# A change to a kernel

A Trainium2 kernel in Tile. Each change is traced through the code before it is run; then its result is given, and at the end why.

## The inputs

From the reference program:

~~~python
D_MODEL = 2048
BATCH = 1
SEQ = 512
DEPTH = 1
D_HGRN = D_MODEL // 2
HGRN_HEAD_DIM = 128
HGRN_HEADS = D_HGRN // HGRN_HEAD_DIM
D_POOL = D_MODEL - D_HGRN
POOL_WINDOWS = (2, 4, 8, 16)
POOL_GROUPS = len(POOL_WINDOWS)
POOL_GROUP_DIM = D_POOL // POOL_GROUPS
D_MIX = D_HGRN + D_POOL
D_IN = 4 * D_HGRN + D_POOL
D_FF = ((8 * D_MODEL // 3 + 255) // 256) * 256
CONV_WIDTH = 3
CHUNK = 64
N_MOD = 6
EPS = 1e-6
kernel_name = 'hymba_style_hgrn2_pool_hybrid'
_drawn_inputs = setup_inputs
def setup_inputs(seed: int = 0):
    key = jax.random.key(seed)
    ks = jax.random.split(key, 17)
    f32 = jnp.float32
    def nrm(k, shape, scale):
        return jax.random.normal(k, shape, f32) * scale
    def gain(k, shape):
        return 1.0 + 0.02 * jax.random.normal(k, shape, f32)
    return {
        'x': nrm(ks[0], (BATCH, SEQ, D_MODEL), 1.0),
        'c': nrm(ks[1], (BATCH, D_MODEL), 1.0),
        'ada_w': nrm(ks[2], (DEPTH, D_MODEL, N_MOD * D_MODEL), 0.5 * D_MODEL ** -0.5),
        'ada_b': nrm(ks[3], (DEPTH, N_MOD * D_MODEL), 0.01),
        'mix_norm_g': gain(ks[4], (DEPTH, D_MODEL)),
        'w_in': nrm(ks[5], (DEPTH, D_MODEL, D_IN), D_MODEL ** -0.5),
        'hgrn_lower_bounds': nrm(ks[6], (DEPTH, D_HGRN), 0.1),
        'hgrn_norm_g': gain(ks[7], (DEPTH, HGRN_HEAD_DIM)),
        'pool_w': nrm(ks[8], (DEPTH, POOL_GROUPS, POOL_GROUP_DIM, POOL_GROUP_DIM), POOL_GROUP_DIM ** -0.5),
        'pool_scale': gain(ks[9], (DEPTH, D_POOL)),
        'w_out': nrm(ks[10], (DEPTH, D_MIX, D_MODEL), D_MIX ** -0.5),
        'ffn_norm_g': gain(ks[11], (DEPTH, D_MODEL)),
        'w_up': nrm(ks[12], (DEPTH, D_MODEL, 2 * D_FF), D_MODEL ** -0.5),
        'conv_w': nrm(ks[13], (DEPTH, CONV_WIDTH, D_FF), CONV_WIDTH ** -0.5),
        'conv_b': nrm(ks[14], (DEPTH, D_FF), 0.01),
        'w_down': nrm(ks[15], (DEPTH, D_FF, D_MODEL), D_FF ** -0.5),
        'final_norm_g': gain(ks[16], (D_MODEL,)),
    }
def setup_inputs(seed=0):
    import zlib
    import numpy as np
    out = dict(_drawn_inputs(seed))
    spreads = {}
    factors = {'ada_b': 4.686,
     'mix_norm_g': 8.0,
     'hgrn_norm_g': 28.116,
     'pool_scale': 24.282,
     'ffn_norm_g': 23.299,
     'conv_b': 64.0,
     'final_norm_g': 8.374}
    for name, (base, spread) in spreads.items():
        noise = np.random.default_rng([zlib.crc32(name.encode()), seed]).standard_normal(out[name].shape)
        drawn = base * np.exp(spread * noise) if base else spread * noise
        out[name] = jnp.asarray(drawn.astype(out[name].dtype))
    for name, factor in factors.items():
        out[name] = (out[name] * factor).astype(out[name].dtype)
    return out
~~~

## The kernel

This version passes the check below. Parts that the changes do not touch are left out, as marked.

~~~python
from contextlib import ExitStack
from functools import partial
import concourse.bass as bass
import concourse.tile as tile
from concourse import mybir
from concourse._compat import with_exitstack
F32 = mybir.dt.float32
F32R = mybir.dt.float32r
U8 = mybir.dt.uint8
AF = mybir.ActivationFunctionType
ALU = mybir.AluOpType
P = 128
T = 512
KT = 16
NH = 8
NCH = T // P
NJ = 44
NP0 = 3
SD = (7, 7, 6)
JD = (4,)
NSP = sum(SD)
NDS = 16 * sum(JD[:-1]) // 8
EPS = 1e-6
LEVELS = (1, 2, 4, 8, 16, 32, 64)
MASKED = (1, 2, 4, 8, 16)
U = 1024
BORD = list(range(16))
PLU = ((16, 16), (19, 19), (16, 16), (16, 48), (16, 16), (13, 13), (16, 16))
C_G1, C_AB, C_G2, C_FG = 0, 16, 112, 128
C_LB, C_NG, C_PS, C_CW, C_CB = 144, 152, 153, 161, 293
C_ID, C_IC, C_N = 337, 465, 481
@with_exitstack
def trunk_kernel(ctx: ExitStack, tc: tile.TileContext, x, c, ada, w_in, w_qft, pool_w, w_out, w_up, w_ds, w_dn, cst, msk, out):
    nc = tc.nc
    V, A, G, E = nc.vector, nc.scalar, nc.gpsimd, nc.tensor
    cp = ctx.enter_context(tc.tile_pool(name="cp", bufs=1))
    sp = ctx.enter_context(tc.tile_pool(name="sp", bufs=1))
    tp = ctx.enter_context(tc.tile_pool(name="tp", bufs=73))
    rp = ctx.enter_context(tc.tile_pool(name="rp", bufs=9))
    wp = ctx.enter_context(tc.tile_pool(name="wp", bufs=3))
    dp = ctx.enter_context(tc.tile_pool(name="dp", bufs=2, space=bass.MemoryType.DRAM))
    pm = ctx.enter_context(tc.tile_pool(name="pm", bufs=4, space=bass.MemoryType.PSUM))
    ph = ctx.enter_context(tc.tile_pool(name="ph", bufs=4, space=bass.MemoryType.PSUM))
    def tt(dt=F32, n=T):
        return tp.tile([P, T], dt, tag="t", name="t")[:, :n]
    def th():
        return sp.tile([P, 256], F32, tag="th", bufs=6, name="th")
    def mm_ps():
        return pm.tile([P, T], F32, tag="mm", name="mm")
    def sm_ps():
        return ph.tile([P, T], F32, tag="sm", name="sm")
    cs = cp.tile([P, C_N], F32, name="cs")
    mk = cp.tile([P, len(MASKED) * 256], U8, name="mk")
    ident = cs[:, C_ID:C_ID + P]
    eps = cp.tile([P, 1], F32, name="eps")
    V.memset(eps, EPS)
    ones_m = cp.tile([P, P], F32, name="ones_m")
    V.memset(ones_m, 1.0 / (P * KT))
    ones_h = cp.tile([P, P], F32, name="ones_h")
    V.memset(ones_h, 1.0 / (P * P))
    ca = [rp.tile([P, U], F32, tag="raw", name="ca") for _ in range(2)]
    for i in range(2):
        nc.sync.dma_start(ca[i], c[:, i * U:(i + 1) * U].partition_broadcast(P))
    for i in range(2):
        A.activation(ca[i], ca[i], AF.Silu)
    lbt = cp.tile([P, NH], F32, name="lbt")
    oml = cp.tile([P, NH], F32, name="oml")
    lp = cp.tile([P, NH], F32, name="lp")
    lr = cp.tile([P, NH], F32, name="lr")
    lraw = cs[:, C_LB:C_LB + NH]
    def exp_ln_table():
        tc.keep_in_program_order(A.preload_act_table_set("natural_log_exp_and_others"))
    exp_ln_table()
    mods = [cp.tile([P, KT], F32, name=f"mod{i}") for i in range(6)]
    def gemv_load(src):
        rs = [rp.tile([P, U], F32, tag="raw", name="raw") for _ in range(2)]
        for i, r in enumerate(rs):
            nc.sync.dma_start(r, src[:, i * U:(i + 1) * U])
        return rs
    def gemv(src, vec, rs=None):
        a = sp.tile([P, 2], F32, tag="acc", bufs=4, name="acc")
        for i, r in enumerate(rs or gemv_load(src)):
            V.scalar_tensor_tensor(out=r, in0=r, scalar=1.0, in1=vec[i], op0=ALU.mult, op1=ALU.mult,
                                   accum_out=a[:, i:i + 1])
        return a
    def ada_tile(m, k, rows=None):
        a = gemv(ada[m * KT + k], ca, rows and rows.pop(k))
        if (m, k) == (1, 0):
            nc.sync.dma_start(cs, cst)
        b = cs[:, C_AB + m * KT + k:C_AB + m * KT + k + 1]
        V.scalar_tensor_tensor(out=mods[m][:, k:k + 1], in0=a[:, 0:1], scalar=a[:, 1:2], in1=b,
                               op0=ALU.add, op1=ALU.add)
    def split_weights(r, n, place=(0, 0)):
        w = wp.tile([P, 2 * U + P], F32R, tag="w", name="w")
        a, b = place
        b += 64 * (b < a)
        h, l = w[:, a:a + n], w[:, U + b:U + b + n]
        A.copy(h, r)
        V.tensor_tensor(l, r, h.bitcast(F32), op=ALU.subtract)
        return h, l
    class Stream:
        def __init__(self, aps, ahead, prep):
            self.aps, self.ahead, self.prep = aps, ahead, prep
            self.raw, self.hl, self.nr, self.np, self.i = {}, {}, 0, 0, -1
        def load(self, upto):
            while self.nr < len(self.aps) and self.nr <= upto:
                r = rp.tile([P, U], F32, tag="raw", name="raw")
                nc.sync.dma_start(r, self.aps[self.nr])
                self.raw[self.nr] = r
                self.nr += 1
        def get(self):
            self.i += 1
            n = (self.i + self.prep) // 2
            self.load(n + self.ahead)
            while self.np < len(self.aps) and self.np <= n:
                self.hl[self.np] = split_weights(self.raw.pop(self.np), U)
                self.np += 1
            u, half = divmod(self.i, 2)
            h, l = self.hl[u] if half == 0 else self.hl.pop(u)
            sl = slice(half * T, (half + 1) * T)
            return h[:, sl], l[:, sl]
    def mm3(o, wH, wL, mH, mL, start, stop):
        E.matmul(o, wH, mH, start=start, stop=False)
        E.matmul(o, wH, mL, start=False, stop=False)
        E.matmul(o, wL, mH, start=False, stop=stop)
    def rstd_of(ps, n=T):
        r = tt(n=n)
        A.activation(r, ps, AF.Ln, bias=eps)
        A.activation(r, r, AF.Exp, scale=-0.5)
        return r
    def hl_tiles():
        return (tp.tile([P, T], F32R, tag="t", name="hh"), tp.tile([P, T], F32R, tag="t", name="hl"))
    def split_scaled(src, sc):
        h, l = hl_tiles()
        A.activation(h, src, AF.Copy, scale=sc)
        V.scalar_tensor_tensor(out=l, in0=src, scalar=sc, in1=h.bitcast(F32), op0=ALU.mult, op1=ALU.subtract)
        return h, l
    def split_shifted(src, sh):
        h, l = hl_tiles()
        A.activation(h, src, AF.Identity, bias=sh)
        V.scalar_tensor_tensor(out=l, in0=src, scalar=sh, in1=h.bitcast(F32), op0=ALU.add, op1=ALU.subtract)
        return h, l
    def split(src, pool=False):
        h, l = hl_tiles()
        A.copy(h, src)
        (G if pool else V).tensor_tensor(l, src, h.bitcast(F32), op=ALU.subtract)
        return h, l
    def sumsq(ssa, k, t, eng):
        if k == 0:
            A.activation(ssa, t, AF.Square)
        else:
            s = tt(n=t.shape[-1])
            A.activation(s, t, AF.Square)
            eng.tensor_tensor(ssa, ssa, s, op=ALU.add)
    units = [w_in[i] for i in range(80)] + [w_out[2 * f + i] for i in range(2) for f in range(KT)]
    units += [w_up[j, q] for j in range(NP0) for q in range(4)]
    st = Stream(units, ahead=0, prep=2)
    accs = [mm_ps() for _ in range(4)] + [sm_ps() for _ in range(4)]
    xs, hs = [], []
    ssa = tt()
    a1 = cp.tile([P, KT], F32, name="a1")
    for k in range(KT):
        ada_tile(1, k)
        xt = tt()
        nc.sync.dma_start(xt, x[k])
        V.scalar_tensor_tensor(out=a1[:, k:k + 1], in0=mods[1][:, k:k + 1], scalar=1.0, in1=cs[:, C_G1 + k:C_G1 + k + 1],
                               op0=ALU.add, op1=ALU.mult)
        sumsq(ssa, k, xt, V)
        xs.append(xt)
        hs.append(split_scaled(xt, a1[:, k:k + 1]))
        for f in range(8):
            if f % 4 == 0:
                wH, wL = st.get()
            sl = slice((f % 4) * P, (f % 4 + 1) * P)
            mm3(accs[f], wH[:, sl], wL[:, sl], hs[k][0], hs[k][1], k == 0, k == KT - 1)
    st.ahead, st.prep = 1, 3
    mf = tt(n=len(MASKED) * 64)
    nc.sync.dma_start(mf, msk)
    for i in range(len(MASKED)):
        G.tensor_copy(mk[:, i * 256:(i + 1) * 256].rearrange("p (n c) -> p n c", n=NCH),
                      mf[:, i * 64:(i + 1) * 64].unsqueeze(1).broadcast_to([P, NCH, 64]))
    V.tensor_tensor(lp, lraw, lraw, op=ALU.subtract)
    A.activation(lp, lp, AF.Exp)
    V.reciprocal(lr, lp)
    V.tensor_tensor(lp, lp, lr, op=ALU.mult)
    V.tensor_tensor(lbt, lp, lp, op=ALU.subtract)
# ... lines 187 to 205 left out
    biases = cp.tile([P, KT + 2 * NP0], F32, name="biases")
    ngs = cp.tile([P, 1], F32, name="ngs")
    V.tensor_scalar(ngs, cs[:, C_NG:C_NG + 1], float(P) ** -0.5, None, ALU.mult)
    def log_sig(z):
        a = tt()
        A.activation(a, z, AF.Abs)
        A.activation(a, a, AF.Exp, scale=-1.0)
        A.activation(a, a, AF.Ln, bias=1.0)
        V.scalar_tensor_tensor(out=a, in0=z, scalar=0.0, in1=a, op0=ALU.min, op1=ALU.subtract)
        return a
    def silu_batch(items):
        for z, b in items:
            tc.keep_in_program_order(A.activation(z, z, AF.Silu, bias=b))
        exp_ln_table()
    def bias_col(f):
        b = BORD.index(f)
        return biases[:, b:b + 1]
    def biased(f):
        z = raw_z.pop(f)
        if f < KT:
            V.tensor_scalar(z, z, bias_col(f), None, ALU.add)
        return z
    def zi(hd, f):
        return 2 * hd + f + (hd >= 4) * 8
    def have(hd, f):
        i = zi(hd, f)
        return nbias[0] > BORD.index(i) if i < KT else i in raw_z
    def fin_q(hd):
        if hd % 2 == 0:
            items = []
            for i in range(2):
                f = zi(hd + i, 0)
                qs[hd + i] = raw_z.pop(f)
                items.append((qs[hd + i], bias_col(f) if f < KT else 0.0))
            silu_batch(items)
        A.activation(qs[hd], qs[hd], AF.Copy, scale=oml[:, hd:hd + 1])
    def fin_f(hd):
        z = biased(zi(hd, 1))
        m = log_sig(z)
        r = tt()
        V.tensor_tensor(r, m, z, op=ALU.subtract)
        kk = tt()
        A.activation(kk, r, AF.Exp)
        A.activation(z, z, AF.Exp, scale=-1.0)
        A.activation(z, z, AF.Ln, scale=lbt[:, hd:hd + 1], bias=1.0)
        V.tensor_tensor(m, m, z, op=ALU.add)
        ks[hd], lfs[hd], rs[hd] = kk, m, r
    def chunks(t):
        return t.rearrange("p (n t) -> p n t", n=NCH)
    def hgrn(hd):
# ... lines 256 to 263 left out
        X = {}
        sls = [slice(n * P, (n + 1) * P) for n in range(NCH)]
        def vw(t, h):
            return t.rearrange("p (b u h) -> p b u h", u=2, h=h)
        def cw(t, h):
            return t[:, :256].rearrange("p (b h) -> p b h", h=h)
        def diag_pe():
            X["d"] = d = sm_ps()
            for sl in sls:
                E.matmul(d[:, sl], kk[:, sl], q[:, sl], start=True, stop=True)
        def diag_cp():
            X["sc"] = sc = tt()
            V.tensor_tensor(chunks(sc), chunks(X.pop("d")), ident.unsqueeze(1).broadcast_to([P, NCH, P]), op=ALU.mult)
# ... lines 277 to 280 left out
            def ends(u):
                return cv[:, :, u, h - 1:h].broadcast_to([P, nb, h])
# ... lines 283 to 307 left out
        def lev_cp(li):
            h = LEVELS[li]
            s, sc = X.pop(("s", li)), X["sc"]
            if h in MASKED:
                V.copy_predicated(vw(sc, h)[:, :, 1, :], cw(mk[:, li * 256:(li + 1) * 256], h), cw(s, h))
            else:
                w = 2 * h
                for b in range(P // w):
                    src = s[b * w:b * w + h, :256].rearrange("p (n b h) -> p n b h", n=NCH, h=h)[:, :, b, :]
                    A.copy(chunks(sc[b * w:b * w + h])[:, :, b * w + h:b * w + w], src)
        def fin_vec():
            ce = chunks(c_)
            X["el"] = el = sp.tile([P, NCH], F32, tag="el", bufs=4, name="el")
            A.activation(el, ce[:, :, P - 1], AF.Exp)
            X["kd"] = r_
            A.activation(r_, r_, AF.Exp)
            A.activation(c_, c_, AF.Exp)
            V.tensor_tensor(q, q, c_, op=ALU.mult)
        def kt_pe():
            kd = X.pop("kd")
            X["kp"] = kp = sm_ps()
            for n in range(NCH - 1):
                E.transpose(kp[:, sls[n]], kd[:, sls[n]], ident)
        def kt_cp():
            X["kT"] = kT = tt()
            A.copy(kT[:, :3 * P], X.pop("kp")[:, :3 * P])
        def s_pe():
            kT, v = X.pop("kT"), vs[hd // 4]
            X["dS"] = dS = sm_ps()
            for n in range(NCH - 1):
                E.matmul(dS[:, sls[n]], kT[:, sls[n]], v[n][:, f0:f0 + P], start=True, stop=True)
        def s_cp():
            dS, el = X.pop("dS"), X.pop("el")
            X["S"] = S = tt()
            A.copy(S[:, sls[0]], dS[:, sls[0]])
            for n in range(1, NCH - 1):
                V.scalar_tensor_tensor(out=S[:, sls[n]], in0=S[:, sls[n - 1]], scalar=el[:, n:n + 1], in1=dS[:, sls[n]],
                                       op0=ALU.mult, op1=ALU.add)
        def o_pe():
            S, sc, v = X.pop("S"), X.pop("sc"), vs[hd // 4]
            X["o"] = o = sm_ps()
            for n in range(NCH):
                E.matmul(o[:, sls[n]], v[n][:, f0:f0 + P], sc[:, sls[n]], start=True, stop=n == 0)
                if n:
                    E.matmul(o[:, sls[n]], S[:, sls[n - 1]], q[:, sls[n]], start=False, stop=True)
        def o_cp():
            o = X.pop("o")
            X["sq"] = sq = tt()
            A.activation(sq, o, AF.Square)
            X["y"] = y = tt()
            A.activation(y, o, AF.Copy, scale=ngs)
        def n_pe():
            X["n"] = nrm = sm_ps()
            E.matmul(nrm, ones_h, X.pop("sq"), start=True, stop=True)
        def n_cp():
            y = X.pop("y")
            V.tensor_tensor(y, y, rstd_of(X.pop("n")), op=ALU.mult)
            ys[hd] = y
        def nop():
            pass
# ... lines 368 to 383 left out
    def fin_u(ui):
# ... lines 385 to 397 left out
        hd_ = sp.tile([P, 16], F32, tag="uh", bufs=2, name="uh")
        V.tensor_tensor(hd_[:, :w - 1], p[:, :w - 1], cs[:, C_IC:C_IC + w - 1], op=ALU.mult)
        V.scalar_tensor_tensor(out=p, in0=p, scalar=1.0 / w, in1=b, op0=ALU.mult, op1=ALU.subtract)
# ... lines 401 to 403 left out
        V.tensor_tensor(l, p, h.bitcast(F32), op=ALU.subtract)
        pooled[ui] = (h, l)
        yield
    POOLW = (2, 4, 8, 16)
    def pool_all():
        for gi in range(4):
# ... lines 410 to 413 left out
            r = rp.tile([P, U], F32, tag="raw", name="raw")
# ... lines 415 to 436 left out
    def pump(n=1):
        for _ in range(n):
            i = 0
            while i < len(bg):
                r = next(bg[i], None)
                if r is None:
                    bg.pop(i)
                elif r:
                    i += 1
                else:
                    break
    pq = []
    def pump_pool():
        while pq:
            try:
                next(pq[0])
                break
            except StopIteration:
                pq.pop(0)
    def bcast_vec(m):
        ps = sm_ps()
        E.transpose(ps[:KT, :P], m, ident)
        row = sp.tile([KT, P], F32, tag="row", bufs=2, name="row")
        A.copy(row, ps[:KT, :P])
        d = dp.tile([KT, P], F32, tag="dv", name="dv")
# ... lines 462 to 464 left out
        for i in range(2):
            r = rp.tile([P, U], F32, tag="raw", name="sb")
# ... lines 467 to 469 left out
    def bias_all():
        sb = bcast_vec(mods[0])
        yield
        for f in range(KT):
            a = gemv(w_qft[f], sb)
            V.tensor_tensor(biases[:, f:f + 1], a[:, 0:1], a[:, 1:2], op=ALU.add)
            nbias[0] += 1
            yield
    def std_tile(srcs, o, side=None):
        n = len(srcs)
        for k in range(n):
            if k % 4 == 0:
                wH, wL = st.get()
            sl = slice((k % 4) * P, (k % 4 + 1) * P)
            mm3(o, wH[:, sl], wL[:, sl], srcs[k][0], srcs[k][1], k == 0, k == n - 1)
            if side is not None and k % 4 == 3:
                side()
    adaq = [(0, k) for k in range(KT)]
    def mk_side(pumps=0.0, adas=0.0, bgs=0.0, pools=0.0):
        acc = [0.0, 0.0, 0.0, 0.0]
        def f():
            for i, (r, fn) in enumerate(((pumps, pump), (adas, ada_next), (bgs, lambda: next(bgen, None)), (pools, pump_pool))):
                acc[i] += r
                while acc[i] >= 1:
                    acc[i] -= 1
                    fn()
        return f
    def ada_next():
        if adaq:
            ada_tile(*adaq.pop(0))
    def x_scale():
        for k in range(KT):
            V.scalar_tensor_tensor(out=xs[k], in0=xs[k], scalar=a1[:, k:k + 1], in1=rb0, op0=ALU.mult, op1=ALU.mult)
            yield
# ... lines 504 to 506 left out
    def resplit1():
        for k in range(len(hs_new), len(hs_new) + 4):
            hs_new.append(split_shifted(xs[k], mods[0][:, k:k + 1]))
# ... lines 510 to 516 left out
        V.tensor_tensor(z, o, rb0, op=ALU.mult)
# ... lines 518 to 543 left out
    for f in range(8, 16):
        o = mm_ps()
        std_tile(hs, o, side=sd)
        z = tt()
        A.copy(z, o)
        raw_z[f + 8] = z
        if f % 2:
            bg.append(hgrn(f // 2))
    proj_i(1, mk_side(pumps=0.75, adas=0.5, pools=0.5))
    for _ in bgen:
# ... lines 554 to 556 left out
    for hd in range(8):
        o = mm_ps()
        std_tile(hs, o, side=sd)
        t = tt()
        A.copy(t, o)
        gs.append(t)
    while pq:
        pump_pool()
    x1 = []
    hs = [split(ys.pop(k)) for k in range(NH, 2 * NH)]
    sd = mk_side(pumps=1, adas=0.5)
    def gate_silu():
        silu_batch([(t, 0.0) for t in gs])
    def gate_y():
        for hd in range(8):
            if hd in ys and gs[hd] is not None:
                V.tensor_tensor(ys[hd], ys[hd], gs[hd], op=ALU.mult)
                gs[hd] = None
    for f in range(KT):
        xr = tt()
        nc.sync.dma_start(xr, x[f])
        o = mm_ps()
        std_tile(hs, o, side=sd)
        V.scalar_tensor_tensor(out=xr, in0=o, scalar=mods[2][:, f:f + 1], in1=xr, op0=ALU.mult, op1=ALU.add)
        x1.append(xr)
        if f == 3:
            gate_silu()
        if f > 3:
            gate_y()
    while bg:
        pump()
        gate_y()
    hs = [split(ys.pop(k)) for k in range(NH)]
    while len(adaq) > KT:
        ada_next()
    a2 = cp.tile([P, KT], F32, name="a2")
    V.scalar_tensor_tensor(out=a2, in0=mods[4], scalar=1.0, in1=cs[:, C_G2:C_G2 + KT], op0=ALU.add, op1=ALU.mult)
    h2 = []
    def scaled(k):
        h2.append(split_scaled(x1[k], a2[:, k:k + 1]))
    sd = mk_side(adas=0.2)
    ssa = tt()
    for f in range(KT):
        o = mm_ps()
        std_tile(hs, o, side=sd)
        V.scalar_tensor_tensor(out=x1[f], in0=o, scalar=mods[2][:, f:f + 1], in1=x1[f], op0=ALU.mult, op1=ALU.add)
        sumsq(ssa, f, x1[f], V)
        if f < 8:
            scaled(f)
    for k in range(8, KT):
        scaled(k)
    def up_mm(hs, mid=None, post=None):
        oa, ov = mm_ps(), mm_ps()
        for kh in range(2):
            for o in (oa, ov):
                for k in (8 * kh, 8 * kh + 4):
                    wH, wL = st.get()
                    for i in range(4):
                        sl = slice(i * P, (i + 1) * P)
                        mm3(o, wH[:, sl], wL[:, sl], *hs[k + i], k + i == 0, k + i == KT - 1)
                    if post is not None:
                        post()
                if o is oa and kh == 0 and mid is not None:
                    mid()
        return oa, ov
    def glu(j, a, v):
        t = tt()
        w0, w1, w2 = (cs[:, C_CW + i * NJ + j:C_CW + i * NJ + j + 1] for i in range(3))
        A.activation(t, a, AF.Identity, scale=w2, bias=cs[:, C_CB + j:C_CB + j + 1])
        V.scalar_tensor_tensor(out=t[:, 1:], in0=a[:, :T - 1], scalar=w1, in1=t[:, 1:], op0=ALU.mult, op1=ALU.add)
        V.scalar_tensor_tensor(out=t[:, 2:], in0=a[:, :T - 2], scalar=w0, in1=t[:, 2:], op0=ALU.mult, op1=ALU.add)
        A.activation(t, t, AF.Silu)
        V.tensor_tensor(t, t, v, op=ALU.mult)
        return t
    P1, Q5, P2, P7, Q3, P6, Q4 = SEQ = range(7)
    BANK = {Q5: "W", Q3: "W", P1: "X", P2: "X", P7: "Z", Q4: "Z", P6: "Y"}
    class Fast:
        def __init__(self, groups):
            self.groups = groups
            self.events = {}
            self.hl, self.raw = {}, {}
            self.at = -100
            for n in range(len(groups)):
                s = 7 * n
                self.put(s - 7, partial(self.load, n, "T", 1))
                self.put(s - 7, partial(self.load, n, P1, 0))
                self.put(s - 4, partial(self.load, n, P2, 2))
                self.put(s - 3, partial(self.first, n))
                self.put(s - 2, partial(self.load, n, Q3, 3))
                self.put(s + 3, partial(self.split, n, P6, "T", False))
                self.put(s + 3, partial(self.fourth, n))
                self.put(s - 1, partial(self.split, n, Q5, "T", False))
                self.put(s - 1, partial(self.dsum, n, "T", 3))
                for i in (P1, P2, P7, Q3):
                    self.put(s + i - 2, partial(self.split, n, i, i, i != P2))
                self.put(s + 4, partial(self.split, n, Q4, "T", True))
        def put(self, step, fn):
            self.events.setdefault(step, []).append(fn)
        def load(self, n, key, q):
            r = self.new(n)
            nc.sync.dma_start(r, self.groups[n][q])
            self.raw[n, key] = r
        def new(self, n):
            return rp.tile([P, U], F32, tag="raw", name="raw")[:, :self.groups[n][0].shape[-1]]
        def first(self, n):
            r = self.new(n)
            V.tensor_tensor(r, self.raw[n, P1], self.raw[n, "T"], op=ALU.add)
            self.raw[n, P7] = self.raw[n, "T"]
            self.raw[n, "T"] = r
            self.dsum(n, P7, 3)
        def dsum(self, n, key, q):
            G.dma_start(self.raw[n, key], self.groups[n][q], accum_op=ALU.add)
        def fourth(self, n):
            t = self.raw[n, "T"]
            V.tensor_tensor(t, t, self.raw.pop((n, P2)), op=ALU.add)
        def split(self, n, i, key, drop):
            self.hl[n, i] = split_weights(self.raw[n, key], self.groups[n][0].shape[-1], PLU[i])
            if drop:
                del self.raw[n, key]
        def upto(self, step):
            for s in range(self.at + 1, step + 1):
                for fn in self.events.pop(s, ()):
                    fn()
            self.at = max(self.at, step)
    groups, off = [[w_up[j, q] for q in range(4)] for j in range(NP0, NJ)], 0
    for m in SD:
        for _ in range(8):
            groups.append([])
            for _ in range(4):
                groups[-1].append(w_ds[off:off + P * m * P].rearrange("(p n) -> p n", p=P))
                off += P * m * P
    fast = Fast(groups)
    nstep = [0]
    def product(n, i, opnd, banks):
        fast.upto(nstep[0])
        nstep[0] += 1
        wH, wL = fast.hl.pop((n, i))
        o = banks[BANK[i]][:, :256]
        first = i in (Q5, P1, P7, P6)
        for k in range(len(opnd)):
            sl = slice(k * P, (k + 1) * P)
            mH, mL = opnd[k]
            E.matmul(o, wH[:, sl], mH, start=first and k == 0, stop=False, skip_group_check=True)
            E.matmul(o, wH[:, sl], mL, start=False, stop=False, skip_group_check=True)
            E.matmul(o, wL[:, sl], mH, start=False, stop=k == len(opnd) - 1, skip_group_check=True)
    def new_banks():
        return {"X": mm_ps(), "Z": mm_ps(), "Y": sm_ps(), "W": sm_ps()}
    def split2(src):
        h, l = split(src)
        return [(h[:, i * 256:(i + 1) * 256], l[:, i * 256:(i + 1) * 256]) for i in range(2)]
    rb2, raws = [], []
    x1d = dp.tile([KT, P, T], F32, tag="x1d", name="x1d", bufs=1)
    def mid():
        ps = sm_ps()
        E.matmul(ps, ones_m, ssa, start=True, stop=True)
        rb2.append(rstd_of(ps))
    for f in range(KT):
        nc.sync.dma_start(x1d[f], x1[f])
    hop = {i: [] for i in range(7)}
    A1, A2 = [], []
    def make_a():
        for k in range(KT):
            V.scalar_tensor_tensor(out=x1[k], in0=x1[k], scalar=a2[:, k:k + 1], in1=rb2[0], op0=ALU.mult, op1=ALU.mult)
            if k % 2 == 0:
                A1.append(tt())
                A2.append(tt())
            c = slice((k % 2) * 256, (k % 2 + 1) * 256)
            A.activation(A1[-1][:, c], x1[k][:, :256], AF.Identity, bias=mods[3][:, k:k + 1])
            A.activation(A2[-1][:, c], x1[k][:, 256:], AF.Identity, bias=mods[3][:, k:k + 1])
            if k % 4 == 3:
                yield
        x1.clear()
    def make_h():
        for m in range(4):
            hop[P1] += split2(A1[m])
        yield
        S1 = []
        for m in range(4):
            t = tt()
            V.tensor_tensor(t, A2[m], A2[m + 4], op=ALU.subtract)
            S1.append(t)
            hop[Q5] += split2(t)
        yield
        for m in range(4):
            hop[P2] += split2(A1[m + 4])
        yield
        for m in range(4):
            V.tensor_tensor(A2[m], A1[m], A2[m], op=ALU.subtract)
            hop[P7] += split2(A2[m])
        yield
        for m in range(4):
            V.tensor_tensor(S1[m], A1[m], S1[m], op=ALU.subtract)
            V.tensor_tensor(A1[m + 4], A1[m + 4], S1[m], op=ALU.subtract)
            hop[Q3] += split2(A1[m + 4])
        yield
        for m in range(4):
            hop[P6] += split2(S1[m])
        yield
        for m in range(4):
            hop[Q4] += split2(A2[m + 4])
    ma, mh = make_a(), make_h()
    vec2 = []
    bload = {}
    def bias_load(i):
        if i < 2 * NP0:
            bload[i] = gemv_load(w_qft[KT + i])
    def bias2(i):
        a = gemv(None, vec2[0], bload.pop(i))
        V.tensor_tensor(biases[:, KT + i:KT + i + 1], a[:, 0:1], a[:, 1:2], op=ALU.add)
        if i == 2 * NP0 - 1:
            vec2.clear()
    ad = dp.tile([NJ - 2 * NSP, P, T], F32, tag="ad", name="ad", bufs=1)
    od = dp.tile([7, NSP, P, 256], F32, tag="od", name="od", bufs=1)
    OIX = {P2: 0, Q4: 1, Q5: 2, P7: 3, Q3: 4, P6: 5, P1: 6}
    held = {}
    def emit(j, t):
        if j >= 2 * NSP:
            nc.sync.dma_start(ad[j - 2 * NSP], t)
            return
        held[j] = t
        if j ^ 1 not in held:
            return
        p = j // 2
        a, b = held.pop(2 * p), held.pop(2 * p + 1)
        s, r = tt(), tt()
        lo, hi = slice(0, 256), slice(256, 512)
        V.tensor_tensor(s[:, lo], a[:, hi], b[:, hi], op=ALU.subtract)
        V.tensor_tensor(s[:, hi], a[:, lo], a[:, hi], op=ALU.subtract)
        V.tensor_tensor(r[:, hi], a[:, lo], s[:, lo], op=ALU.subtract)
        V.tensor_tensor(r[:, lo], b[:, lo], r[:, hi], op=ALU.subtract)
        for i, q in ((0, b), (2, s), (4, r)):
            nc.sync.dma_start(od[i:i + 2, p].rearrange("i p t -> p i t"), q.rearrange("p (i t) -> p i t", i=2))
        nc.sync.dma_start(od[6, p], a[:, lo])
    def late(jj):
        for i in (2 * jj, 2 * jj + 1):
            V.tensor_scalar(raws[i], raws[i], biases[:, KT + i:KT + i + 1], None, ALU.add)
        emit(jj, glu(jj, raws[2 * jj], raws[2 * jj + 1]))
        raws[2 * jj] = raws[2 * jj + 1] = None
    sides = [None, [lambda: next(ma, None)] * 4 + [partial(bias_load, 0), partial(bias2, 0), partial(bias_load, 1), partial(bias2, 1)],
             [partial(bias_load, 2), partial(bias2, 2), partial(bias_load, 3), partial(bias2, 3)]]
    def side2():
        q = sides[jj]
        if q:
            q.pop(0)()
        elif jj == NP0 - 1:
            next(mh, None)
    for jj in range(NP0):
        pr = up_mm(h2, mid if jj == 0 else None, side2 if jj else None)
        for o in pr:
            z = tt()
            V.tensor_tensor(z, o, rb2[0], op=ALU.mult)
            raws.append(z)
        if jj == 0:
            while adaq:
                ada_next()
            vec2.append(bcast_vec(mods[3]))
        if jj == NP0 - 2:
            fast.upto(-5)
    h2.clear()
    todo = {(1, P7): partial(late, 0), (2, P1): partial(bias_load, 4), (2, Q4): partial(bias2, 4), (3, P7): partial(late, 1),
            (4, P1): partial(bias_load, 5), (4, Q4): partial(bias2, 5), (5, P7): partial(late, 2)}
    arow = {}
    def ada_load(k):
        arow[k] = gemv_load(ada[5 * KT + k])
    for k in range(KT):
        todo[7 + 2 * k, P1] = partial(ada_load, k)
        todo[7 + 2 * k, Q4] = partial(ada_tile, 5, k, arow)
    def group(n, opnds, ready=None, done=None):
        b = new_banks()
        a, v = tt(), tt()
        u, e = th(), th()
        for i in SEQ:
            if ready is not None:
                ready(i)
            product(n, i, opnds[i], b)
            X, Y, Z, W = (b[k][:, :256] for k in "XYZW")
            if i == P1:
                A.copy(u, X)
            elif i == Q5:
                A.copy(e, W)
            elif i == P2:
                A.copy(a[:, :256], X)
            elif i == P7:
                V.tensor_tensor(e, e, Z, op=ALU.subtract)
            elif i == P6:
                V.tensor_tensor(u, u, Y, op=ALU.subtract)
                V.tensor_tensor(v[:, 256:], e, u, op=ALU.subtract)
                V.tensor_tensor(v[:, :256], W, u, op=ALU.subtract)
            elif i == Q4:
                V.tensor_tensor(a[:, 256:], Z, u, op=ALU.add)
            if done is not None:
                done(i)
            if (n, i) in todo:
                todo.pop((n, i))()
        return a, v
    def hop_ready(i):
        while len(hop[i]) < 8:
            next(mh, None)
    seq = [(f, k) for ci, n in enumerate(JD) for f in range(KT) for k in range(n)]
    class Down:
        def __init__(self):
            self.raw, self.hl, self.nl, self.ns, self.at = {}, {}, 0, 0, 0
        def load(self, upto):
            while self.nl < min(upto, w_dn.shape[0]):
                r = rp.tile([P, U], F32, tag="raw", name="raw")
                nc.sync.dma_start(r, w_dn[self.nl])
                self.raw[self.nl] = r
                self.nl += 1
        def split(self, upto):
            while self.ns < min(upto, NDS):
                self.hl[self.ns] = split_weights(self.raw.pop(self.ns), U)
                self.ns += 1
        def get(self):
            u, c = divmod(self.at, 8)
            if c == 0:
                self.load(u + 6)
                self.split(u + 3)
                self.hl.pop(u - 1, None)
            self.at += 1
            wH, wL = self.hl[u]
            return wH[:, c * P:(c + 1) * P], wL[:, c * P:(c + 1) * P]
    dn = Down()
    dact = []
    def act_pair(p):
        r = rp.tile([P, U], F32, tag="raw", name="raw")
        nc.sync.dma_start(r.rearrange("p (i t) -> p i t", i=2), ad[2 * p:2 * p + 2].rearrange("i p t -> p i t"))
        for i in range(2):
            dact.append(split(r[:, i * T:(i + 1) * T]))
    npair = [0]
    def act_more(upto):
        while npair[0] < upto:
            act_pair(npair[0])
            npair[0] += 1
    dop = []
    def operands(c, i):
        p0, m = sum(SD[:c]), SD[c]
        res = []
        for q in range(0, m, 4):
            w = min(4, m - q)
            r = rp.tile([P, U], F32, tag="raw", name="raw")
            nc.sync.dma_start(r[:, :w * 256].rearrange("p (m t) -> p m t", m=w),
                              od[OIX[i], p0 + q:p0 + q + w].rearrange("m p t -> p m t"))
            for g in range(0, w, 2):
                src = r[:, g * 256:(g + min(2, w - g)) * 256]
                if w - g > 1:
                    res += split2(src)
                else:
                    t = tp.tile([P, T], F32R, tag="t", name="hh")
                    h, l = t[:, :256], t[:, 256:]
                    A.copy(h, src)
                    V.tensor_tensor(l, src, h.bitcast(F32), op=ALU.subtract)
                    res.append((h, l))
        return res
    def handover(c, old):
        def f(i):
            old[i] = None
            if c < len(SD):
                dop[c][i] = operands(c, i)
            else:
                act_more(min(JD[0] // 2, i))
                if i >= P6:
                    if NDS:
                        dn.load(2 * (i - P6) + 2)
                        dn.split(i - P6 + 1)
                    else:
                        ws_next()
        return f
    for m in SD:
        dop.append({})
    x1 += [None] * KT
    def x1_load(f):
        if f < KT:
            x1[f] = tt()
            nc.sync.dma_start(x1[f], x1d[f])
    ws = []
    def ws_next():
        u = NDS + len(ws) // 2
        if u < w_dn.shape[0]:
            dn.load(u + 4)
            r = dn.raw.pop(u)
            ws.extend(split(r[:, i * T:(i + 1) * T]) for i in range(2))
    pend = None
    for n in range(NJ - NP0):
        r = (n + NP0,) + group(n, hop, hop_ready if n == 0 else None, handover(0, hop) if n == NJ - NP0 - 1 else None)
        if pend is not None:
            emit(pend[0], glu(*pend))
        pend = r
    emit(pend[0], glu(*pend))
    ng = NJ - NP0
    for c in range(len(SD)):
        for f in range(8):
            if c == 0:
                x1_load(f)
                x1_load(f + 8)
            a, v = group(ng, dop[c], None, handover(c + 1, dop[c]) if f == 7 else None)
            ng += 1
            for i, q in ((f + 8, v), (f, a)):
                V.scalar_tensor_tensor(out=x1[i], in0=q, scalar=mods[5][:, i:i + 1], in1=x1[i], op0=ALU.mult, op1=ALU.add)
    act_more(JD[0] // 2)
    for ci, n in enumerate(JD[:-1]):
        nxt = sum(JD[:ci + 2]) // 2
        for f in range(KT):
            o = mm_ps() if f % 2 else sm_ps()
            for k in range(n):
                wH, wL = dn.get()
                mm3(o, wH, wL, *dact[k], k == 0, k == n - 1)
            if f >= 4 and f % 2 == 0:
                act_more(min(nxt, npair[0] + 1))
            if ci == len(JD) - 2 and f >= 6 and f % 2 == 0:
                ws_next()
            V.scalar_tensor_tensor(out=x1[f], in0=o, scalar=mods[5][:, f:f + 1], in1=x1[f], op0=ALU.mult, op1=ALU.add)
        act_more(nxt)
        del dact[:n]
    exp_ln_table()
    ssa = tt()
    HT = T // 2
    n = JD[-1]
    for hf in range(2):
        c0 = slice(hf * HT, (hf + 1) * HT)
        xf = [x1[f][:, c0] for f in range(KT)]
        sl2 = []
        for f in range(KT):
            if f % 2 == 0:
                ws_next()
            wH, wL = ws[f]
            o = (mm_ps() if f % 2 else sm_ps())[:, :HT]
            for k in range(n):
                sl = slice(k * P, (k + 1) * P)
                mm3(o, wH[:, sl], wL[:, sl], dact[k][0][:, c0], dact[k][1][:, c0], k == 0, k == n - 1)
            V.scalar_tensor_tensor(out=xf[f], in0=o, scalar=mods[5][:, f:f + 1], in1=xf[f], op0=ALU.mult, op1=ALU.add)
            if f < KT - 2:
                sumsq(ssa[:, c0], f, xf[f], V)
            else:
                sl2.append(tt(n=HT))
                A.activation(sl2[-1], xf[f], AF.Square)
        for f in range(KT):
            A.activation(xf[f], xf[f], AF.Copy, scale=cs[:, C_FG + f:C_FG + f + 1])
        ps = sm_ps()[:, :HT]
        E.matmul(ps, ones_m, ssa[:, c0], start=True, stop=False)
        E.matmul(ps, ones_m, sl2[0], start=False, stop=False)
        E.matmul(ps, ones_m, sl2[1], start=False, stop=True)
        rb = rstd_of(ps, HT)
        for g in range(4):
            ob = rp.tile([P, U], F32, tag="raw", name="ob")
            for i in range(4):
                f = 4 * g + i
                (G if i == 2 else V).tensor_tensor(ob[:, i * HT:(i + 1) * HT], xf[f], rb, op=ALU.mult)
            nc.sync.dma_start(out[4 * g:4 * g + 4, :, c0].rearrange("f p t -> p f t"),
                              ob.rearrange("p (f t) -> p f t", f=4))
def _layout(inputs):
    import numpy as np
    def ac(a):
        return np.ascontiguousarray(a)
    def cols(v):
        return v.reshape(-1, P).T
    x = ac(inputs["x"][0].T).reshape(KT, P, T)
    ada = ac(inputs["ada_w"][0].T).reshape(96, P, KT * P)
    def std(w):
        k, f = w.shape
        w = w.reshape(2, k // 2 // P, P, f // P, P).transpose(3, 0, 2, 1, 4)
        return ac(w).reshape(2 * (f // P), P, U)
# ... lines 1018 to 1025 left out
    qfu = np.concatenate([qf[:, :4].reshape(2048, 8, P), u.reshape(2048, 8, P)], axis=1)[:, BORD]
    up0 = np.stack([inputs["w_up"][0][:, (h * NJ + j) * P:(h * NJ + j + 1) * P] for j in range(NP0) for h in range(2)], axis=1)
    w_qft = ac(np.concatenate([qfu, up0], axis=1).transpose(1, 2, 0))
    pool_w = ac(inputs["pool_w"][0].reshape(4, 2, P, 256).transpose(0, 2, 1, 3)).reshape(4, P, 512)
    wo = inputs["w_out"][0]
    w_out = std(np.concatenate([wo[1024:], wo[:1024]], axis=0))
    w_up = ac(inputs["w_up"][0].reshape(2, 8, P, 2, NJ, P).transpose(4, 0, 3, 2, 1, 5)).reshape(NJ, 4, P, U)
    wd = inputs["w_down"][0].reshape(NJ, P, KT, P)
    w_ds, p0 = [], 0
    for m in SD:
        w = wd[2 * p0:2 * (p0 + m)].reshape(m, 2, P, 2, 8, P).transpose(4, 1, 3, 2, 0, 5)
        w_ds.append(ac(w).reshape(-1))
        p0 += m
    w_ds = np.concatenate(w_ds)
    wd = wd[2 * NSP:]
    w_dn = np.concatenate([wd[sum(JD[:i]):sum(JD[:i + 1])].transpose(2, 0, 1, 3).reshape(-1, P, P) for i in range(len(JD))])
    w_dn = ac(w_dn.reshape(-1, 8, P, P).transpose(0, 2, 1, 3)).reshape(-1, P, U)
    cw = inputs["conv_w"][0]
    t = np.arange(16)
# ... lines 1045 to 1048 left out
        np.eye(P, dtype=np.float32), np.broadcast_to((1.0 / (t + 1)).astype(np.float32), (P, 16)),
# ... lines 1050 to 1052 left out
    for h in MASKED:
        j = np.arange(64)[None, :]
        tpos = (j // h) * 2 * h + h + j % h
        ms.append(((s // (2 * h) == tpos // (2 * h)) & (s % (2 * h) < h)).astype(np.float32))
    msk = np.concatenate(ms, axis=1)
    return [x, ac(inputs["c"]), ada, ac(w_in), w_qft, pool_w, w_out, w_up, w_ds, w_dn, ac(cst), ac(msk)]
def kernel(**inputs):
    import numpy as _np
# ... lines 1061 to 1066 left out
    for i, a in enumerate(_layout({k: _np.asarray(v) for k, v in inputs.items()})):
        arrays[f"in_{i}_dram"] = a
        args.append(nc.dram_tensor(f"in_{i}_dram", a.shape, _mybir.dt.from_np(a.dtype), kind="ExternalInput").ap())
    args.append(nc.dram_tensor("out_0_dram", (KT, P, T), F32, kind="ExternalOutput").ap())
# ... lines 1071 to 1076 left out
~~~

## The check

Each version is built for the chip and then run in the instruction-level simulator with its race detector on. The run must end, and the outputs must be finite and agree with the reference within bounds. A version can fail by a data race, a semaphore race, a deadlock, NaN or inf, wrong values, a read of memory that it has not written, or a refusal by the build. The simulator fills memory that was never written with NaN and refuses most reads of bytes that still belong to an earlier tile. Tile gives a tile its slot at its first write; tiles of one tag take their slots in the order in which the code first writes them, while other ready work may be reordered; a deadlock over slots is found when the kernel is built.

## Change 1, to the kernel above

~~~diff
--- before.py
+++ after.py
@@ -16,8 +16,9 @@
 NCH = T // P
 NJ = 44
 NP0 = 3
-SD = (7, 7, 6)
-JD = (4,)
+SD = (6, 6, 6)
+MID = (3, 3, 2)
+JD = (4, 4)
 NSP = sum(SD)
 NDS = 16 * sum(JD[:-1]) // 8
 EPS = 1e-6
@@ -35,8 +36,8 @@
     V, A, G, E = nc.vector, nc.scalar, nc.gpsimd, nc.tensor
     cp = ctx.enter_context(tc.tile_pool(name="cp", bufs=1))
     sp = ctx.enter_context(tc.tile_pool(name="sp", bufs=1))
-    tp = ctx.enter_context(tc.tile_pool(name="tp", bufs=73))
-    rp = ctx.enter_context(tc.tile_pool(name="rp", bufs=9))
+    tp = ctx.enter_context(tc.tile_pool(name="tp", bufs=74))
+    rp = ctx.enter_context(tc.tile_pool(name="rp", bufs=8))
     wp = ctx.enter_context(tc.tile_pool(name="wp", bufs=3))
     dp = ctx.enter_context(tc.tile_pool(name="dp", bufs=2, space=bass.MemoryType.DRAM))
     pm = ctx.enter_context(tc.tile_pool(name="pm", bufs=4, space=bass.MemoryType.PSUM))
@@ -83,8 +84,8 @@
             V.scalar_tensor_tensor(out=r, in0=r, scalar=1.0, in1=vec[i], op0=ALU.mult, op1=ALU.mult,
                                    accum_out=a[:, i:i + 1])
         return a
-    def ada_tile(m, k, rows=None):
-        a = gemv(ada[m * KT + k], ca, rows and rows.pop(k))
+    def ada_tile(m, k):
+        a = gemv(ada[m * KT + k], ca)
         if (m, k) == (1, 0):
             nc.sync.dma_start(cs, cst)
         b = cs[:, C_AB + m * KT + k:C_AB + m * KT + k + 1]
@@ -631,13 +632,21 @@
     P1, Q5, P2, P7, Q3, P6, Q4 = SEQ = range(7)
     BANK = {Q5: "W", Q3: "W", P1: "X", P2: "X", P7: "Z", Q4: "Z", P6: "Y"}
     class Fast:
-        def __init__(self, groups):
+        def __init__(self, groups, extra):
             self.groups = groups
             self.events = {}
             self.hl, self.raw = {}, {}
             self.at = -100
+            self.start = []
+            u = 0
             for n in range(len(groups)):
-                s = 7 * n
+                for _ in range(extra.get(n, 0)):
+                    s = 7 * n + u
+                    self.put(s - 4, partial(self.load_plain, u))
+                    self.put(s - 2, partial(self.split_plain, u))
+                    u += 1
+                s = 7 * n + u
+                self.start.append(s)
                 self.put(s - 7, partial(self.load, n, "T", 1))
                 self.put(s - 7, partial(self.load, n, P1, 0))
                 self.put(s - 4, partial(self.load, n, P2, 2))
@@ -656,6 +665,12 @@
             r = self.new(n)
             nc.sync.dma_start(r, self.groups[n][q])
             self.raw[n, key] = r
+        def load_plain(self, u):
+            r = rp.tile([P, U], F32, tag="raw", name="raw")
+            nc.sync.dma_start(r, w_dn[u])
+            self.raw["p", u] = r
+        def split_plain(self, u):
+            self.hl["p", u] = split_weights(self.raw.pop(("p", u)), U)
         def new(self, n):
             return rp.tile([P, U], F32, tag="raw", name="raw")[:, :self.groups[n][0].shape[-1]]
         def first(self, n):
@@ -685,7 +700,8 @@
             for _ in range(4):
                 groups[-1].append(w_ds[off:off + P * m * P].rearrange("(p n) -> p n", p=P))
                 off += P * m * P
-    fast = Fast(groups)
+    NU = NJ - NP0
+    fast = Fast(groups, {NU + 8 * c: m for c, m in enumerate(MID)})
     nstep = [0]
     def product(n, i, opnd, banks):
         fast.upto(nstep[0])
@@ -816,11 +832,22 @@
     todo = {(1, P7): partial(late, 0), (2, P1): partial(bias_load, 4), (2, Q4): partial(bias2, 4), (3, P7): partial(late, 1),
             (4, P1): partial(bias_load, 5), (4, Q4): partial(bias2, 5), (5, P7): partial(late, 2)}
     arow = {}
-    def ada_load(k):
-        arow[k] = gemv_load(ada[5 * KT + k])
-    for k in range(KT):
-        todo[7 + 2 * k, P1] = partial(ada_load, k)
-        todo[7 + 2 * k, Q4] = partial(ada_tile, 5, k, arow)
+    def ada_load(i):
+        arow[i] = r = rp.tile([P, U], F32, tag="raw", name="raw")
+        nc.sync.dma_start(r, ada[5 * KT + i // 2][:, i % 2 * U:(i % 2 + 1) * U])
+    def ada_half(i):
+        if i % 2 == 0:
+            arow["a"] = sp.tile([P, 2], F32, tag="acc", bufs=4, name="acc")
+        a, r, k = arow["a"], arow.pop(i), i // 2
+        V.scalar_tensor_tensor(out=r, in0=r, scalar=1.0, in1=ca[i % 2], op0=ALU.mult, op1=ALU.mult,
+                               accum_out=a[:, i % 2:i % 2 + 1])
+        if i % 2:
+            b = cs[:, C_AB + 5 * KT + k:C_AB + 5 * KT + k + 1]
+            V.scalar_tensor_tensor(out=mods[5][:, k:k + 1], in0=a[:, 0:1], scalar=a[:, 1:2], in1=b,
+                                   op0=ALU.add, op1=ALU.add)
+    for i in range(2 * KT):
+        todo[7 + i, P2] = partial(ada_load, i)
+        todo[7 + i, P6] = partial(ada_half, i)
     def group(n, opnds, ready=None, done=None):
         b = new_banks()
         a, v = tt(), tt()
@@ -876,6 +903,7 @@
             wH, wL = self.hl[u]
             return wH[:, c * P:(c + 1) * P], wL[:, c * P:(c + 1) * P]
     dn = Down()
+    dn.nl = NDS
     dact = []
     def act_pair(p):
         r = rp.tile([P, U], F32, tag="raw", name="raw")
@@ -888,42 +916,38 @@
             act_pair(npair[0])
             npair[0] += 1
     dop = []
-    def operands(c, i):
+    oraw = {}
+    def oload(c, i):
         p0, m = sum(SD[:c]), SD[c]
-        res = []
+        oraw[c, i] = []
         for q in range(0, m, 4):
             w = min(4, m - q)
             r = rp.tile([P, U], F32, tag="raw", name="raw")
             nc.sync.dma_start(r[:, :w * 256].rearrange("p (m t) -> p m t", m=w),
                               od[OIX[i], p0 + q:p0 + q + w].rearrange("m p t -> p m t"))
+            oraw[c, i].append((r, w))
+    def osplit(c, i):
+        dop[c][i] = []
+        for r, w in oraw.pop((c, i)):
             for g in range(0, w, 2):
-                src = r[:, g * 256:(g + min(2, w - g)) * 256]
-                if w - g > 1:
-                    res += split2(src)
-                else:
-                    t = tp.tile([P, T], F32R, tag="t", name="hh")
-                    h, l = t[:, :256], t[:, 256:]
-                    A.copy(h, src)
-                    V.tensor_tensor(l, src, h.bitcast(F32), op=ALU.subtract)
-                    res.append((h, l))
-        return res
-    def handover(c, old):
+                dop[c][i] += split2(r[:, g * 256:(g + 2) * 256])
+    for c, m in enumerate(MID):
+        F = fast.start[NU + 8 * c]
+        M = F - m
+        for i, t in zip(SEQ, (M - 4, M - 2, M, M + 1, M + 2, F + 1, F + 3)):
+            fast.put(t - 3, partial(oload, c, i))
+            fast.put(t, partial(osplit, c, i))
+    def release(old, c):
         def f(i):
             old[i] = None
-            if c < len(SD):
-                dop[c][i] = operands(c, i)
-            else:
-                act_more(min(JD[0] // 2, i))
+            if c == len(SD):
+                act_more(JD[0] // 2 + min(JD[1] // 2, i))
                 if i >= P6:
-                    if NDS:
-                        dn.load(2 * (i - P6) + 2)
-                        dn.split(i - P6 + 1)
-                    else:
-                        ws_next()
+                    ws_next()
         return f
     for m in SD:
         dop.append({})
-    x1 += [None] * KT
+    x1[:] = [None] * KT
     def x1_load(f):
         if f < KT:
             x1[f] = tt()
@@ -936,37 +960,42 @@
             r = dn.raw.pop(u)
             ws.extend(split(r[:, i * T:(i + 1) * T]) for i in range(2))
     pend = None
-    for n in range(NJ - NP0):
-        r = (n + NP0,) + group(n, hop, hop_ready if n == 0 else None, handover(0, hop) if n == NJ - NP0 - 1 else None)
+    for n in range(NU):
+        r = (n + NP0,) + group(n, hop, hop_ready if n == 0 else None, release(hop, 0) if n == NU - 1 else None)
         if pend is not None:
             emit(pend[0], glu(*pend))
         pend = r
     emit(pend[0], glu(*pend))
-    ng = NJ - NP0
+    act_more(JD[0] // 2)
+    ng, up = NU, 0
+    def middle(u):
+        fast.upto(nstep[0])
+        nstep[0] += 1
+        wH, wL = fast.hl.pop(("p", u))
+        for f in (2 * u, 2 * u + 1):
+            if x1[f] is None:
+                x1_load(f)
+            o = mm_ps() if f % 2 else sm_ps()
+            for k in range(JD[0]):
+                sl = slice((f % 2 * JD[0] + k) * P, (f % 2 * JD[0] + k + 1) * P)
+                mm3(o, wH[:, sl], wL[:, sl], *dact[k], k == 0, k == JD[0] - 1)
+            V.scalar_tensor_tensor(out=x1[f], in0=o, scalar=mods[5][:, f:f + 1], in1=x1[f], op0=ALU.mult, op1=ALU.add)
     for c in range(len(SD)):
+        if c == 0:
+            for f in range(2 * MID[0]):
+                x1_load(f)
+        for _ in range(MID[c]):
+            middle(up)
+            up += 1
         for f in range(8):
-            if c == 0:
-                x1_load(f)
-                x1_load(f + 8)
-            a, v = group(ng, dop[c], None, handover(c + 1, dop[c]) if f == 7 else None)
+            for i in (f, f + 8):
+                if x1[i] is None:
+                    x1_load(i)
+            a, v = group(ng, dop[c], None, release(dop[c], c + 1) if f == 7 else None)
             ng += 1
             for i, q in ((f + 8, v), (f, a)):
                 V.scalar_tensor_tensor(out=x1[i], in0=q, scalar=mods[5][:, i:i + 1], in1=x1[i], op0=ALU.mult, op1=ALU.add)
-    act_more(JD[0] // 2)
-    for ci, n in enumerate(JD[:-1]):
-        nxt = sum(JD[:ci + 2]) // 2
-        for f in range(KT):
-            o = mm_ps() if f % 2 else sm_ps()
-            for k in range(n):
-                wH, wL = dn.get()
-                mm3(o, wH, wL, *dact[k], k == 0, k == n - 1)
-            if f >= 4 and f % 2 == 0:
-                act_more(min(nxt, npair[0] + 1))
-            if ci == len(JD) - 2 and f >= 6 and f % 2 == 0:
-                ws_next()
-            V.scalar_tensor_tensor(out=x1[f], in0=o, scalar=mods[5][:, f:f + 1], in1=x1[f], op0=ALU.mult, op1=ALU.add)
-        act_more(nxt)
-        del dact[:n]
+    del dact[:JD[0]]
     exp_ln_table()
     ssa = tt()
     HT = T // 2
~~~

### Trace

1. The diff, hunk by hunk.
 - Constants: `SD=(6,6,6)`, `MID=(3,3,2)`, `JD=(4,4)`, so `NSP`=18 and `NDS`=8.
 - Pools: `tp` 73→74 slots (2 KiB each), `rp` 9→8 slots (4 KiB each). Net SBUF use falls by 2 KiB.
 - `ada_tile` loses `rows`.
 - `Fast`: plain units from `w_dn` are placed between groups, with `start` recording steps. Tags `raw` and `w`.
 - `Fast(groups, {41:3, 49:3, 57:2})`.
 - `ada_load`/`ada_half`: one `raw` tile per half row, with an `acc` tile spanning two groups.
 - `dn.nl = NDS`.
 - `operands` becomes `oload` (tag `raw`) and `osplit` (tag `t`), both scheduled as `Fast` events.
 - `handover` becomes `release`.
 - The main loop gains `middle(u)` and a prefetch by `x1_load`, `act_more(JD[0] // 2)` moves ahead of it, and the old `JD[:-1]` loop is gone.

2. Shapes. `NJ - 2*NSP` = 44-36 = 8 tiles in `ad`, and sum(JD)=8. `w_dn` holds 8·16 blocks of 128 columns in units of 8, so 16 units: 0..7 for the first JD part, 8..15 for the last. A middle unit holds f=2u and 2u+1 with 4 k-tiles each. `(f % 2 * JD[0] + k) * P` covers 0..7 blocks. sum(MID)=8 uses all eight units. `ws_next` starts at u=NDS=8, and `dn.nl = 8` makes `dn.load` begin there. Indices close.

3. Steps. Groups 0..40 take steps 0..286. For n=41 the plain units sit at 287, 288, 289, and `start[41]` = 287+3 = 290. For n=49, 343+3 = 346 is the first plain step, and eight groups from 290 end at 345. For n=57, 399+6 = 405, while group 49 starts at 349 and eight groups end at 404. `nstep` in `middle` and `product` agrees.

4. Is `mods[5]` complete before its first read? `todo[7 + i, P6]` runs for i=0..31, so groups 7..38. The first read is in `middle(0)`, after group 40. The two halves of `acc` are written for even and odd i before both are read. Closed by `if i % 2:`.

5. Are operands present when read? `opnds[i]` is evaluated before `fast.upto` inside `product`, so the split must run a step earlier. For c=0: M=287, F=290, splits at 283, 285, 287, 288, 289, 291, 293; products at 290..296. Every split is earlier. For c=2, M=F-2, and the latest are F+1 for P6 at F+5 and F+3 for Q4 at F+6. Closed. `od` is complete after j=35, which is emitted after group 33, well before step 280.

6. `w` has 3 slots. Each product or plain unit splits two steps ahead, one per step: at step t the units t, t+1, t+2 are live. Closed, provided the raws arrive.

7. `raw` has 8 slots. Does the passing code's count exceed its 9? In code order, a steady group holds up to 6, plus 2 for `ca`, 2 for `vec2` and 2 for `bload`: 12. Code-order liveness is therefore not the bound; a slot can be freed by later code that is ready. The bound is the set of tiles whose last reader depends on a tile not yet placed. In a group that set peaks at T0, P1, P2 and the new T (P1 and T0 are read by `first`, which writes T). With `ca` and `vec2` this makes 2+2+4 = 8. The early groups fit exactly in 8.

8. The handover from `hop` to `dop[0]` needs the same count. By group 39 both `vec2` and `ca` are done, so all 8 slots are open. `raw` first writes in code order from step 280, two tiles per `oload` since m=6 gives w=4 and w=2:
 - 280: O(P1)×2; 282: O(Q5)×2.
 - 283: plain u0, then T0 and P1 of group 41 (s-7).
 - 284: u1, then O(P2)×2 (t=287, loaded at t-3).
 - 285: u2, then O(P7)×2.
 - 286: P2 of group 41 (s-4), then O(Q3)×2.
 - after group 40, before `middle(0)`: two tiles in `act_pair`.
 - 287: T of group 41, from `first` at s-3.

9. Which of these can be freed before the tiles behind them are placed?
 - O(P1) and O(Q5) are split at 283 and 285. Their `t` tiles come while hop operands are being released. They free.
 - u0, u1, u2 are split into `w` slots released by group 40's matmuls (Q3, P6, Q4). They free.
 - Group 40's own raws free as in step 7.
 - T0 and P1 of group 41 are both read by `V.tensor_tensor(r, self.raw[n, P1], self.raw[n, "T"], op=ALU.add)`, whose output r is the T tile, last in the list. They are held.
 - P2 of group 41 is read at steps 290 and 293. It is held.

10. Do O(P2), O(P7), O(Q3) free? Their readers are the `split2` calls in `osplit` at 287, 288, 289. The first two-tile write of those is in tag `t`. Step 287 is reached in `fast.upto(nstep[0])` of `middle(0)`. Before that call the code runs `act_more(JD[0] // 2)`, whose `dact.append(split(...))` writes eight `t` tiles. Tiles of one tag are first written in code order, so the `t` tiles of `osplit(0, P2)` come after those of `dact`. The `dact` tiles read the `raw` tile of `act_pair`, which lies behind O(Q3) in the `raw` order. So O(P2), O(P7) and O(Q3) are all held until the `act_pair` tiles have slots.

11. Count when the second O(Q3) tile asks for a slot: T0, P1, O(P2)×2, O(P7)×2, P2, O(Q3) first = 8. All eight slots are held, and none can be released:
 - T0, P1, P2 wait on the T tile, behind the request.
 - The five O tiles wait on `t` tiles behind `dact`, which waits on `act_pair`, also behind the request.
 Nothing outside the cycle breaks it. Even had that tile fitted, `act_pair` needs one more slot.

12. Could reordering help? Freed engines may run ready work early, but this cycle is made of the order of first writes in `raw` and in `t`, plus data dependences; those do not move. The old code had no such cycle: `operands` loaded and split at one place, so its raw tiles and their `t` tiles kept the same relative order.

13. Remaining places, briefly. `tp` at full load: 42 (dop) + 8 (dact) + 16 (x1) + 2 (a, v) = 68, within 74. In `release(..., 3)`, `act_more(2 + min(2, i))` brings pairs 2 and 3, and `del dact[:4]` leaves those four. `middle` PSUM uses one `mm` or `sm` tile with a start/stop chain of its own. `_layout` is partly left out, but its printed `w_dn` lines suffice. The Trainium skill does not say anything on slot order; the rule applied is the one given with the check.

14. Weighing: the values and indices trace correctly. The single fault is the slot cycle between `raw` (8 slots) and `t` at steps 284 to 287. It holds on every schedule and would be found while the kernel is built. The forecast is a deadlock over slots.

Verdict before the run: it deadlocks (chance of passing: 6 in 100).

### Result

The version deadlocked.

~~~text
DeadlockException: Deadlock detected!
Tile w_16533 (needed by I-16534, InstTensorCopy from kernel.py::99) is waiting for a slot of tag 'w' (without tag= or offset=, a tile's tag is its name) of pool 'wp' (bufs=3); all of that tag's slots are held by w_16357, w_16405, w_16485.
Tile raw_16412 (needed by I-16413, InstDMACopy from kernel.py::926) is waiting for a slot of tag 'raw' (without tag= or offset=, a tile's tag is its name) of pool 'rp' (bufs=8); all of that tag's slots are held by raw_16283, raw_16285, raw_16329, raw_16331, raw_16374, raw_16376, raw_16408, raw_16410.
If the tiles on a line above must be live at the same time, raise bufs= for their tag or give some of them another tag.
  line 1100, in kernel: with _tile.TileContext(nc) as tc:
~~~

## Trying a fix

Step 11 found it. raw_16412 is the second O(Q3) tile; raw_16283 to raw_16410 are its eight holders. w_16357, w_16405 and w_16485 are u0 to u2, held for `middle(0)`. `act_more(JD[0] // 2)` must precede the operand splits; `release` at P1 offers eight `t` slots.

~~~diff
--- before.py
+++ after.py
@@ -941,4 +941,6 @@
         def f(i):
             old[i] = None
+            if c == 0:
+                act_more(JD[0] // 2)
             if c == len(SD):
                 act_more(JD[0] // 2 + min(JD[1] // 2, i))
@@ -967,5 +969,4 @@
         pend = r
     emit(pend[0], glu(*pend))
-    act_more(JD[0] // 2)
     ng, up = NU, 0
     def middle(u):
~~~

Pairs 0 and 1 load after O(P1) at step 280, with `ad` tiles 0 to 3 already emitted. Their eight `t` tiles replace P1's eight hop tiles. Later O tiles can then split before the new T, leaving T0, P1 and P2 held. The handovers at groups 49 and 57 recount the same way, below 74 `t` slots. The main risk is a second fault in the tail or the middle units that the deadlock hid. Chance of passing: 85 in 100.

The patched version passed the check.

The run confirms that the patch cures the fault in the build and the simulator; it was not run on a chip. The prefetch and the middle units stay, and `dact` holds its eight `t` slots from group 40's P1 on. "must precede the operand splits" is too strong: O(P1) and O(Q5) could split without it. "held for `middle(0)`" fits u0; `middle(1)` and `middle(2)` read u1 and u2.

## Why change 1 failed

The rule comes from the check: a tile gets its slot at its first write, and tiles of one tag are first written in code order. A cycle can therefore run through two tags, here `raw` and `t`. In the original kernel `operands` loaded and split in one place, so no load of another `raw` tile stood between an operand's load and its split.

On a chip. The build stops while the instructions are being ordered, so no program exists and nothing reaches a chip.

The trace in hindsight. The forecast was right, and steps 8 to 11 decided it. The wait through `act_pair` was read from the code, as the message does not name it; the patched version, which moves only that call, bears it out. Step 9's three plain units in `w` are the message's other line. Step 7's fit of the early groups in 8 slots held for `raw`, since ordering got past them to step 286. The 74 slots of `tp` in step 13 held in the patched version, which built and passed, and no second fault showed. `_layout` played no part.

To carry over. When loads are moved ahead of the code that consumes them, list per tag the tiles that still have a read to come at the next request, and follow each reader's output tile through its own tag's order. A load inserted between prefetch and consumption can close a cycle across two tags.
